# A change to a kernel

A Trainium2 kernel in raw Bass. Each change is traced through the code before it is run; then its result is given, and at the end why.

## The inputs

From the reference program:

~~~python
D_MODEL = 1024
BATCH = 1
SEQ = 1024
DEPTH = 1
D_MIX = D_MODEL
CONV_GROUPS = 4
CONV_WIDTH = D_MIX // 4
CONV_K = 3
SB_HEADS = 6
SB_HEAD_DIM = 64
SB_WIDTH = SB_HEADS * SB_HEAD_DIM
SB_BLOCK = 128
GLA_HEADS = 4
GLA_WIDTH = D_MIX - CONV_WIDTH - SB_WIDTH
GLA_DV = GLA_WIDTH // GLA_HEADS
GLA_DK = GLA_DV // 2
GLA_KEY_WIDTH = GLA_HEADS * GLA_DK
GLA_GATE_RANK = 16
GLA_GATE_NORM = 16.0
GLA_CHUNK = 64
PROJ_SIZES = (CONV_WIDTH, CONV_WIDTH, CONV_WIDTH,
              SB_WIDTH, SB_WIDTH, SB_WIDTH,
              GLA_KEY_WIDTH, GLA_KEY_WIDTH, GLA_WIDTH, GLA_WIDTH, GLA_GATE_RANK)
D_PROJ = 3 * CONV_WIDTH + 3 * SB_WIDTH + 2 * GLA_KEY_WIDTH + 2 * GLA_WIDTH + GLA_GATE_RANK
N_EXPERTS = 16
N_GROUPS = 4
EXPERTS_PER_GROUP = N_EXPERTS // N_GROUPS
TOP_K = 2
D_EXPERT = 512
ALPHA = (2 * DEPTH) ** 0.25
BETA = (8 * DEPTH) ** -0.25
LN_EPS = 1e-5
RMS_EPS = 1e-6
kernel_name = "hybrid_conv_sb_gla_grouped_moe_deepnorm"
_drawn_inputs = setup_inputs
def setup_inputs(seed: int = 0) -> dict:
    key = jax.random.key(seed)
    ks = jax.random.split(key, 20)
    f32 = jnp.float32
    nrm = lambda k, shape, s: jax.random.normal(k, shape, f32) * s
    x = nrm(ks[0], (BATCH, SEQ, D_MODEL), 1.0)
    w_in = nrm(ks[1], (DEPTH, D_MODEL, D_PROJ), D_MODEL ** -0.5)
    conv_w = nrm(ks[2], (DEPTH, CONV_K, CONV_WIDTH), CONV_K ** -0.5)
    conv_b = nrm(ks[3], (DEPTH, CONV_WIDTH), 0.01)
    gla_w_gate2 = nrm(ks[4], (DEPTH, GLA_GATE_RANK, GLA_KEY_WIDTH), GLA_GATE_RANK ** -0.5)
    gla_b_gate = nrm(ks[5], (DEPTH, GLA_KEY_WIDTH), 0.01)
    gla_norm_w = 1.0 + nrm(ks[6], (DEPTH, GLA_DV), 0.01)
    w_out = nrm(ks[7], (DEPTH, D_MIX, D_MODEL), D_MIX ** -0.5 * BETA)
    ln1_g = 1.0 + nrm(ks[8], (DEPTH, D_MODEL), 0.01)
    ln1_b = nrm(ks[9], (DEPTH, D_MODEL), 0.01)
    router_w = nrm(ks[10], (D_MODEL, N_EXPERTS), D_MODEL ** -0.5)
    router_bias = nrm(ks[11], (N_EXPERTS,), 0.01)
    w1 = nrm(ks[12], (DEPTH, N_EXPERTS, D_MODEL, D_EXPERT), D_MODEL ** -0.5)
    w3 = nrm(ks[13], (DEPTH, N_EXPERTS, D_MODEL, D_EXPERT), D_MODEL ** -0.5)
    w2 = nrm(ks[14], (DEPTH, N_EXPERTS, D_EXPERT, D_MODEL), D_EXPERT ** -0.5 * BETA)
    ln2_g = 1.0 + nrm(ks[15], (DEPTH, D_MODEL), 0.01)
    ln2_b = nrm(ks[16], (DEPTH, D_MODEL), 0.01)
    return {"x": x, "w_in": w_in, "conv_w": conv_w, "conv_b": conv_b,
            "gla_w_gate2": gla_w_gate2, "gla_b_gate": gla_b_gate, "gla_norm_w": gla_norm_w,
            "w_out": w_out, "ln1_g": ln1_g, "ln1_b": ln1_b,
            "router_w": router_w, "router_bias": router_bias,
            "w1": w1, "w3": w3, "w2": w2, "ln2_g": ln2_g, "ln2_b": ln2_b}
def setup_inputs(seed=0):
    import zlib
    import numpy as np
    out = dict(_drawn_inputs(seed))
    spreads = {}
    factors = {'conv_b': 6.544, 'gla_b_gate': 7.431, 'gla_norm_w': 5.377, 'ln2_g': 5.728, 'ln2_b': 5.715}
    for name, (base, spread) in spreads.items():
        noise = np.random.default_rng([zlib.crc32(name.encode()), seed]).standard_normal(out[name].shape)
        drawn = base * np.exp(spread * noise) if base else spread * noise
        out[name] = __import__('jax').numpy.asarray(drawn.astype(out[name].dtype))
    for name, factor in factors.items():
        out[name] = (out[name] * factor).astype(out[name].dtype)
    return out
~~~

## The kernel

This version passes the check below. Parts that the changes do not touch are left out, as marked.

~~~python
import math
import concourse.bass as bass
from concourse import mybir
from contextlib import ExitStack
F32, F32R, BF16 = mybir.dt.float32, mybir.dt.float32r, mybir.dt.bfloat16
I32, U32 = mybir.dt.int32, mybir.dt.uint32
ALU = mybir.AluOpType
ACT = mybir.ActivationFunctionType
AX = mybir.AxisListType
P = 128
D = 1024
T = 1024
NT = T // P
# ... lines 14 to 21 left out
OFF = {}
# ... lines 23 to 32 left out
ALPHA = 2 ** 0.25
# ... lines 34 to 71 left out
NE, NGRP = 16, 4
EPG = NE // NGRP
DE = 512
NF = DE // P
TW = 160
TR = TW - P
MAXPASS = -(-T // TW)
NROW = MAXPASS * NE * TW
NPIECE = 3 * NF
BIG = float(1 << 20)
def build(nc, I, out):
    ctx = ExitStack()
    with ctx:
        base = 16512
        def at(name, offset, shape, dt=F32):
            return nc.alloc_sbuf_tensor_at(name, shape, dt, offset=base + offset)
        def sem(name):
            return ctx.enter_context(nc.semaphore(name))
        K = 1024
# ... lines 91 to 105 left out
        R = 148 * K
# ... lines 107 to 134 left out
        pz = [ctx.enter_context(nc.psum_tensor(f"pz{i}", [P, 1024], F32)) for i in range(2)]
# ... lines 136 to 149 left out
        xres = at("xres", 88 * K, [P, 2, D])
        x1 = at("x1", 128 * K, [P, 2, D])
        x1T = at("x1T", 136 * K, [P, NK, P])
        lnp = at("lnp", 140 * K, [P, 2, D])
        SMALL = {F32: 4, U32: 4, I32: 4, BF16: 2}
        place = [R + 48 * K]
        def small(name, shape, dt=F32):
            place[0] += -place[0] % 32
            t = at(name, place[0], shape, dt)
            place[0] += math.prod(shape[1:]) * SMALL[dt]
            return t
        rw = small("rw", [P, NK, NE])
        rb = small("rb", [P, NE])
# ... lines 163 to 169 stand in the diff
        bna = small("bna", [P, 2])
        rst = small("rst", [P, 2])
        passes = small("passes", [P, MAXPASS - 1])
        pcmp = small("pcmp", [P, MAXPASS - 1])
        zidl = small("zidl", [P, NROW // P], U32)
        trib = small("trib", [P, P], BF16)
        oneb = small("oneb", [P, P], BF16)
        idxA = small("idxA", [P, 1], U32)
        idxB = small("idxB", [TR, 1], U32)
        cstat = small("cstat", [P, NT, 2, 6])
        cmv = small("cmv", [P, NT, 2])
        crs = small("crs", [P, NT, 2])
# ... lines 182 to 207 left out
        rr12 = small("rr12", [P, 2, NT])
# ... lines 209 to 211 left out
        er = at("er", R, [P, NPIECE, D])
        eh = at("eh", 0, [P, NPIECE, D], F32R)
        el = at("el", 48 * K, [P, NPIECE, D], F32R)
        xgA = rt("xgA", 6 * K, [P, D])
        xgB = rt("xgB", 10 * K, [TR, D])
# ... lines 217 to 219 left out
        sil = rt("sil", 24 * K + 5120, [P, 2, TW])
        hf = rt("hf", 24 * K + 6400, [P, NF, TW])
        h2 = rt("h2", 24 * K + 8960, [P, NF, 2 * TW], F32R)
# ... lines 223 to 230 stand in the diff
        x1_dram = nc.dram_tensor("x1_scratch", [T, D], F32).ap()
        y_dram = nc.dram_tensor("y_scratch", [NROW, D], F32).ap()
        idl_dram = nc.dram_tensor("slot_tokens", [NROW, 1], U32).ap()
        ob = [[pp[0][:, :], pp[1][:, :]], [pz[0][:, 0:512], pz[0][:, 512:1024]]]
        xb = [pa_[:, 0:2 * TW], po[:, 0:2 * TW]]
        names = ("xt_ps xt_hi xt_lo w_in0 w_in1 wg_in w_hi_ok w_lo_ok proj_ps proj_ev gg_ev "
                 "const_in const_ok gate_ps n_ok m_ok ge_ok gl_ok gsp_ok cs_ok gexp_ok gmul_ok dec_ok sc_ps kt_ps kteN_ok sT_ok "
                 "kv_ps st_ok o_ps gsq_ok gms_ok rstd_ok gy_ok gyT_ps gyT_ev gs_ok "
                 "z_ps zc_ok e_ok ln_ok sp_ok spm_ok sfx_ok arg_ok a_ok am_ok aT_ps aT_ev o_done o_ev conv_ok ggs_ok").split()
        names += [f"x_in{i}" for i in range(NT)]
# ... lines 241 to 247 stand in the diff
        block = ctx.enter_context(nc.Block())
        hs = [0, 64]
        def w_cols(n):
# ... lines 251 to 263 left out
        def load_expert(sp, j, e, first=False):
            b = NE * j + e
            for p in range(NPIECE):
                if not first:
                    sp.wait_ge(S["el_ok"], NPIECE * b - NPIECE + p + 1)
                if p < 2 * NF:
                    src = (w1v, w3v)[p % 2][:, bass.ds(e, 1), :, (p // 2) * P:(p // 2 + 1) * P]
                    dst = er[:, p:p + 1, :].rearrange("p e (k f) -> p e k f", k=NK)
                else:
# ... lines 273 to 285 stand in the diff
            with eng.Fori(1, NE - 1) as e:
                block(NE * j + e, True)
            block(NE * j + NE - 1, False)
        def first_block(b):
            return isinstance(b, int) and b == 0
        def norm_stats(dve, buf, s, src, n, done, i, read):
            dve.wait_ge(S[src], n)
            for h in range(2):
                dve.bn_stats(bns[:, h, :], buf[:, s, h * 512:h * 512 + 512]).then_inc(S[done], 1)
            dve.wait_ge(S[done], 4 * i + 2)
# ... lines 296 to 310 stand in the diff
            for i in range(NT):
                sp.dma_start(x_row[:, i, :], I["x"][0, i * P:(i + 1) * P, :]).then_inc(S[f"x_in{i}"], 16)
            sp.wait_ge(S["const_ok"], 5)
            for n in range(4):
                kind, hp = T_FIRST[n]
                src = OFF["g_q"] if kind == "gq" else OFF["g_k"]
                for h in range(2):
                    c0 = src + (2 * hp + h) * GLA_DK
# ... lines 319 to 340 left out
            for i in range(NT):
# ... lines 342 to 350 left out
                if i >= 1:
                    sp.wait_ge(S["x1_ok"], 3 * i)
                    sp.dma_start(x1_dram[(i - 1) * P:i * P, :], x1[:, (i - 1) % 2, :]).then_inc(S[f"x1_st{(i - 1) % 2}"], 16)
            sp.wait_ge(S["x1_ok"], 3 * NT)
# ... lines 355 to 369 stand in the diff
                if i < NT - 1:
                    sp.wait_ge(S["cfin_ok"], i + 1)
                else:
                    sp.wait_ge(S["clast_ok"], 1)
                sp.dma_start(out[0, i * P:(i + 1) * P, :], cx[:, i, :]).then_inc(S["out_st"], 16)
            sp.wait_ge(S["out_st"], 16 * NT)
        @block.gpsimd
        def _(pool):
# ... lines 378 to 423 left out
            for b in range(2):
# ... lines 425 to 427 left out
                for buf, ids in ((xgA, firstA), (xgB, firstB)):
                    pool.indirect_dma_start(buf[:, :], None, x1_dram, bass.IndirectOffsetOnAxis(ids[:, b:b + 1], 0)).then_inc(S["xg_in"], 16)
# ... lines 430 to 433 left out
            def gather(b):
                pool.dma_start(idxA[:, :], idl_dram[bass.ds(b * TW, P), :]).then_inc(S["idx_in"], 16)
                pool.dma_start(idxB[:, :], idl_dram[bass.ds(b * TW + P, TR), :]).then_inc(S["idx_in"], 16)
                pool.wait_ge(S["idx_in"], 32 * b - 32)
                pool.wait_ge(S["xtr_ps"], NF * b)
                pool.sem_inc(S["pool_go"], 1)
                pool.indirect_dma_start(xgA[:, :], None, x1_dram, bass.IndirectOffsetOnAxis(idxA[:, 0:1], 0)).then_inc(S["xg_in"], 16)
                pool.indirect_dma_start(xgB[:, :], None, x1_dram, bass.IndirectOffsetOnAxis(idxB[:, 0:1], 0)).then_inc(S["xg_in"], 16)
                pool.wait_ge(S["xg_in"], 32 * b + 32)
                pool.sem_inc(S["pool_go"], 1)
            def store(b):
                pool.wait_ge(S["yA0_ev"], b + 1)
                pool.wait_ge(S["yA1_ev"], b + 1)
                pool.dma_start(y_dram[bass.ds(b * TW, P), :], yA[:, :]).then_inc(S["y_out"], 16)
                pool.wait_ge(S["yB_ev"], 2 * b + 2)
                pool.dma_start(y_dram[bass.ds(b * TW + P, TR), :], yB[:, :]).then_inc(S["y_out"], 16)
            def pool_pass(j):
                if not isinstance(j, int):
                    gather(NE * j)
                    gather(NE * j + 1)
                with pool.Fori(2, NE) as e:
# ... lines 455 to 461 stand in the diff
                pool.memset(xgA[:, :], 0.0).then_inc(S["zrow_ok"], 1)
                pool.wait_ge(S["zrow_ok"], 1)
                with pool.Fori(NE * TW // P, NROW // P) as r:
                    pool.dma_start(y_dram[bass.ds(r * P, P), :], xgA[:, :]).then_inc(S["y_zero"], 16)
# ... lines 466 to 476 stand in the diff
                token_rows(y_dram[0:NE * TW, :])
# ... lines 478 to 484 stand in the diff
                rh, rl = rhs(k)
                pe.matmul(dst, lh, rh, start=(k == k_first), stop=False)
# ... lines 487 to 492 left out
        def _(pe):
# ... lines 494 to 526 left out
            for i in range(NT):
                pe.wait_ge(S[f"x_in{i}"], 16)
# ... lines 529 to 723 left out
            def pe_block(b, nxt):
                pe.wait_ge(S["xTl_ok"], 4 * b + 4)
                for f in range(NF):
                    if f >= 2 or not first_block(b):
                        pe.wait_ge(S["sum_ok"], 4 * b + f - 1)
                    if f == 1 and not first_block(b):
                        pe.wait_ge(S["yB_ev"], 2 * b)
                    for w in range(2):
                        p = 2 * f + w
                        bank = pz[f % 2][:, w * 512:w * 512 + 2 * TW]
                        pe.wait_ge(S["el_ok"], NPIECE * b + p + 1)
# ... lines 735 to 746 left out
                for f in range(NF):
                    pe.wait_ge(S["hl_ok"], 4 * b + f + 1)
                    pe.wait_ge(S["el_ok"], NPIECE * b + 2 * NF + f + 1)
# ... lines 750 to 755 left out
                if nxt:
                    x_transposes(b + 1, (2, 3))
                for f in range(NF):
                    for half in range(2):
                        w = slice(half * 512, half * 512 + 512)
                        pe.matmul(pz[1][0:2 * TR, w], h2[:, f, P:TW + TR], eh[:, 2 * NF + f, w],
                                  start=(f == 0), stop=False, skip_group_check=True)
                        last = pe.matmul(pz[1][0:TR, w], h2[:, f, P:TW], el[:, 2 * NF + f, w], start=False, stop=(f == NF - 1),
                                         skip_group_check=True)
                    last.then_inc(S["piece_done"], 1)
# ... lines 766 to 772 stand in the diff
            if n < CHUNK_F0:
                return FILL_N0 + NT * ((n - CHUNK_N0) // 3 + 1)
            return FILL_F0 + 2 * (n - CHUNK_F0) + 2
        def wait_raw(eng, n):
            if n < 4:
                eng.wait_ge(S["wg_in"], 16 * 9)
            else:
                eng.wait_ge(S[f"w_in{n % 2}"], 16 * ((n - 4) // 2 + 1))
        @block.scalar
        def _(act):
# ... lines 783 to 796 left out
            def split_hi(n):
# ... lines 798 to 802 left out
                act.activation(hi[:, s, :], raw_chunk(n), ACT.Copy).then_inc(S["w_hi_ok"], 1)
            def evac(f, dst, scale=1.0, cols=512):
                act.wait_ge(S["proj_ps"], f + 1)
                act.activation(dst, pp[f % 2][:, 0:cols], ACT.Copy, scale=scale).then_inc(S["proj_ev"], 1)
            for c in range(2 * NT):
                i, half = c // 2, c % 2
                act.wait_ge(S["xt_ps"], c + 1)
                act.activation(xT_hi[:, 4 * half:4 * half + 4, i * P:(i + 1) * P],
                               xt_bank[c % 4].rearrange("p (k t) -> p k t", k=4), ACT.Copy).then_inc(S["xt_hi"], 1)
# ... lines 812 to 821 left out
            def gate_steps(hp):
                act.wait_ge(S["m_ok"], hp + 1)
                act.activation(tB[:, :], tB[:, :], ACT.Exp).then_inc(S["ge_ok"], 1)
                act.wait_ge(S["ge_ok"], hp + 1)
                act.activation(tB[:, :], tB[:, :], ACT.Ln, bias=1.0).then_inc(S["gl_ok"], 1)
                yield
                act.wait_ge(S["cs_ok"], 17 * hp + 16)
                act.activation(tB[:, :], tA[:, :], ACT.Exp, scale=-1.0 / GATE_NORM).then_inc(S["gexp_ok"], 1)
                act.activation(tC[:, :], tA[:, :], ACT.Exp, scale=1.0 / GATE_NORM).then_inc(S["gexp_ok"], 1)
                yield
                act.wait_ge(S["cs_ok"], 17 * hp + 17)
                act.activation(tB[:, :], tB[:, :], ACT.Exp, scale=1.0 / GATE_NORM).then_inc(S["gexp_ok"], 1)
                act.activation(dec[:, hp, :], tA[:, :].rearrange("p (c t) -> p c t", t=GLA_C)[:, :, GLA_C - 1],
                               ACT.Exp, scale=-1.0 / GATE_NORM).then_inc(S["dec_ok"], 1)
# ... lines 836 to 850 left out
            for t in range(NT + 2):
                if t < NT:
# ... lines 853 to 855 left out
                    act.activation(kteN[:, :, :], kt_bank.rearrange("p (h c) -> p h c", h=2), ACT.Copy).then_inc(S["kteN_ok"], 1)
# ... lines 857 to 861 left out
                if t >= 2:
                    act.wait_ge(S["gyT_ps"], t - 1)
                    act.activation(mix[:, 5:8, (t - 2) * P:(t - 1) * P], po[:, 0:3 * P].rearrange("p (j t) -> p j t", j=3),
                                   ACT.Copy).then_inc(S["gyT_ev"], 1)
# ... lines 866 to 873 left out
            def softplus_of(u):
                W = (UNITS[u][1] + 1) * P
                act.wait_ge(S["zc_ok"], u + 1)
                act.activation(E[:, u % 2, 0:W], E[:, u % 2, 0:W], ACT.Exp).then_inc(S["e_ok"], 1)
                act.wait_ge(S["e_ok"], u + 1)
                act.activation(E[:, u % 2, 0:W], E[:, u % 2, 0:W], ACT.Ln, bias=1.0).then_inc(S["ln_ok"], 1)
            def weights_of(u):
                W = (UNITS[u][1] + 1) * P
                act.wait_ge(S["arg_ok"], u + 1)
                act.activation(SP[:, u % 2, 0:W], SP[:, u % 2, 0:W], ACT.Exp).then_inc(S["a_ok"], 1)
            def weights_out(u, half):
# ... lines 885 to 889 left out
                act.activation(aT[:, u % 2, lo:hi, :], pa_[:, 0:(hi - lo) * P].rearrange("p (j t) -> p j t", t=P),
                               ACT.Copy).then_inc(S["aT_ev"], 1)
# ... lines 892 to 903 left out
            def split_wo_hi(k):
# ... lines 905 to 907 left out
                act.activation(wo_hi[:, k, :], wo_raw[k % 4], ACT.Copy).then_inc(S["wo_hi_ok"], 1)
# ... lines 909 to 911 left out
            for u, (p, i, h) in enumerate(UNITS):
# ... lines 913 to 917 left out
                if h == 0 and u >= 2:
                    pp_, ii = UNITS[u - 1][0], UNITS[u - 1][1]
                    act.wait_ge(S["o_done"], u)
                    act.activation(mix[:, 2 + pp_, ii * P:(ii + 1) * P], po[:, 0:P], ACT.Copy).then_inc(S["o_ev"], 1)
# ... lines 922 to 931 left out
            def mix_hi(i):
# ... lines 933 to 938 left out
                act.activation(mixh[:, i % 2, :, :], mix[:, :, i * P:(i + 1) * P], ACT.Copy).then_inc(S["mixh_ok"], 1)
# ... lines 940 to 943 left out
            act.activation(mix[:, 2 + NPAIR - 1, (NT - 1) * P:NT * P], po[:, 0:P], ACT.Copy).then_inc(S["o_ev"], 1)
# ... lines 945 to 949 left out
            for i in range(NT + 2):
                if i + 1 < NT:
                    mix_hi(i + 1)
                if i >= 2:
# ... lines 954 to 956 left out
                    act.activation(x1T[:, :, :], pz[1][:, :].rearrange("p (k t) -> p k t", k=NK), ACT.Copy).then_inc(S["x1t_ev"], 1)
                if i < NT:
                    act.wait_ge(S["bn_ok"], 4 * i + 4)
                    act.activation(rst[:, 0:1], rst[:, 0:1], ACT.Ln).then_inc(S["lrs_ok"], 1)
                    act.wait_ge(S["lrs_ok"], 2 * i + 1)
                    act.activation(rst[:, 1:2], rst[:, 0:1], ACT.Exp, scale=-0.5).then_inc(S["lrs_ok"], 1)
            act.wait_ge(S["lg_ps"], NT)
            act.activation(rs[:, :, :], pa_[:, 0:NT * NE].rearrange("p (i e) -> p i e", e=NE), ACT.Exp, scale=-1.0).then_inc(S["rexp_ok"], 1)
            def piece_hi(b, p):
                act.wait_ge(S[f"e_in{p}"], 16 * b + 16)
                if not (isinstance(b, int) and b == 0):
                    act.wait_ge(S["piece_done"], NPIECE * b - NPIECE + p + 1)
                act.activation(eh[:, p, :], er[:, p, :], ACT.Copy).then_inc(S["eh_ok"], 1)
            def x_hi(b, rounds=range(4)):
# ... lines 971 to 976 stand in the diff
                    act.activation(cross[:, f % 2, :, :], pz[f % 2][:, :].rearrange("p (w c) -> p w c", w=2)[:, :, TW:2 * TW],
                                   ACT.Copy).then_inc(S["cross_ok"], 1)
                    if nxt and f < NF - 1:
# ... lines 980 to 982 left out
                    if nxt and f < NF - 1:
                        piece_hi(b + 1, 2 * f + 1)
                    act.wait_ge(S["h_ok"], 4 * b + f + 1)
                    act.activation(h2[:, f, 0:TW], hf[:, f, :], ACT.Copy).then_inc(S["hh_ok"], 1)
                if nxt:
                    x_hi(b + 1, (0, 1))
# ... lines 989 to 994 stand in the diff
                act.activation(yA[:, 512:], pp[1][:, :], ACT.Copy).then_inc(S["yA1_ev"], 1)
# ... lines 996 to 1001 stand in the diff
                for half in range(2):
                    act.activation(yBl[:, half * 512:half * 512 + 512], pz[1][TR:2 * TR, half * 512:half * 512 + 512], ACT.Copy)\
                        .then_inc(S["yBl_ok"], 1)
                if nxt:
                    piece_hi(b + 1, NPIECE - 1)
            def act_pass(j):
                b0 = NE * j
                if isinstance(j, int):
                    act.wait_ge(S["ob_ps"], 2 * NT)
                    act.wait_ge(S["res_ok"], 2 * NT)
                for p in range(NPIECE):
                    piece_hi(b0, p)
# ... lines 1014 to 1034 stand in the diff
                dve.wait_ge(S["w_hi_ok"], n + 1)
                hi, lo, s = slot_of(n)
                dve.tensor_tensor(lo[:, s, :], raw_chunk(n), hi[:, s, :].bitcast(F32), ALU.subtract)\
# ... lines 1038 to 1047 left out
            for hp in range(2):
                if hp == 1:
                    dve.wait_ge(S["dec_ok"], 1)
                for half in range(2):
                    dve.wait_ge(S["gate_ps"], 2 * hp + half + 1)
                    dve.tensor_scalar(tA[:, half * 512:half * 512 + 512], gate_bank[2 * hp + half], bg[:, hp:hp + 1], -1.0,
                                      ALU.add, ALU.mult).then_inc(S["n_ok"], 1)
# ... lines 1055 to 1059 left out
                for c in range(T // GLA_C):
                    cs = slice(c * GLA_C, (c + 1) * GLA_C)
                    dve.tensor_tensor_scan(tA[:, cs], tB[:, cs], zeros[:, :], 0.0, ALU.add, ALU.add).then_inc(S["cs_ok"], 1)
                dve.wait_ge(S["gate_ps"], 4)
                dve.wait_ge(S["gexp_ok"], 3 * hp + 1)
                dve.tensor_tensor(gq[:, hp, :], gq[:, hp, :], tB[:, :], ALU.mult).then_inc(S["gmul_ok"], 1)
                dve.wait_ge(S["gexp_ok"], 3 * hp + 2)
                dve.tensor_tensor(kin[:, hp, :], gk[:, hp, :], tC[:, :], ALU.mult).then_inc(S["gmul_ok"], 1)
# ... lines 1068 to 1075 left out
                dve.tensor_tensor(gk[:, hp, :], gk[:, hp, :], tB[:, :], ALU.mult).then_inc(S["gmul_ok"], 1)
            split_lo(CHUNK_N0 + 4)
            split_lo(CHUNK_N0 + 5)
            for t in range(NT):
                dve.wait_ge(S["gg_ev"], t + 1)
                dve.tensor_tensor(gg[:, t, :].rearrange("p (h d) -> p h d", h=GLA_H), gg[:, t, :].rearrange("p (h d) -> p h d", h=GLA_H),
                                  nw[:, :].unsqueeze(1).to_broadcast([P, GLA_H, GLA_DV]), ALU.mult).then_inc(S["ggs_ok"], 1)
                if t in (1, 3, 5):
                    split_lo(CHUNK_N0 + 6 + t // 2)
            for t in range(NT + 1):
                if t < NT:
# ... lines 1087 to 1089 left out
                    dve.tensor_tensor(sT[:, :, :, :], sc_banks,
                                      trimask[:, :].unsqueeze(1).unsqueeze(1).to_broadcast([P, 2, 2, P]), ALU.mult).then_inc(S["sT_ok"], 1)
                if t >= 1:
# ... lines 1093 to 1097 left out
                    dve.tensor_scalar(gms[:, 0:4], gms[:, 0:4], 1.0 / GLA_DV, RMS_EPS, ALU.mult, ALU.add).then_inc(S["gms_ok"], 1)
# ... lines 1099 to 1101 left out
                    dve.tensor_tensor(gy[:, :].rearrange("p (h d) -> p h d", h=GLA_H), pa_[:, 0:GLA_W].rearrange("p (h d) -> p h d", h=GLA_H),
                                      gms[:, 4:8].unsqueeze(2).to_broadcast([P, GLA_H, GLA_DV]), ALU.mult).then_inc(S["gs_ok"], 1)
                    dve.wait_ge(S["gs_ok"], c + 1)
                    dve.wait_ge(S["ggs_ok"], c + 1)
                    dve.tensor_tensor(gy[:, :], gy[:, :], gg[:, c, :], ALU.mult).then_inc(S["gy_ok"], 1)
                if t < NT:
                    dve.wait_ge(S["kv_ps"], t + 1)
                    for cc in range(2):
# ... lines 1110 to 1116 left out
                        for hp in range(2):
                            for h in range(2):
                                r = slice(hs[h], hs[h] + 64)
                                c_ = slice(h * GLA_DV, (h + 1) * GLA_DV)
                                dve.scalar_tensor_tensor(S_st[r, hp, (ch + 1) % 4, c_], S_st[r, hp, ch % 4, c_],
                                                         dec[r, hp, ch:ch + 1],
                                                         kv_bank[cc][r, hp * 192 + h * GLA_DV:hp * 192 + (h + 1) * GLA_DV],
                                                         ALU.mult, ALU.add).then_inc(S["st_ok"], 1)
# ... lines 1125 to 1129 left out
            def conv_step(ct, k):
# ... lines 1131 to 1137 left out
                if k == 0:
                    ins = dve.tensor_tensor(u_, u_, conv_in[:, 1, :], ALU.mult)
                elif k == 1:
                    ins = dve.tensor_scalar(y, u_, cw[:, 0, ct:ct + 1], cb[:, ct:ct + 1], ALU.mult, ALU.add)
                elif k < 4:
                    i = k - 1
                    ins = dve.scalar_tensor_tensor(y[:, i:], u_[:, :T - i], cw[:, i, ct:ct + 1], y[:, i:], ALU.mult, ALU.add)
                else:
                    ins = dve.tensor_tensor(y, y, conv_in[:, 2, :], ALU.mult)
# ... lines 1147 to 1189 left out
            for i in range(NT):
# ... lines 1191 to 1197 left out
                for half in range(2):
                    hsl = slice(half * 512, half * 512 + 512)
                    dve.wait_ge(S["ob_ps"], 2 * i + half + 1)
                    dve.scalar_tensor_tensor(x1[:, s, hsl], xres[:, s, hsl], ALPHA, ob[s][half], ALU.mult, ALU.add).then_inc(S["res_ok"], 1)
                norm_stats(dve, x1, s, "res_ok", 2 * i + 2, "bn_ok", i, "lrs_ok")
                dve.wait_ge(S["lrs_ok"], 2 * i + 2)
                dve.tensor_scalar(x1[:, s, :], x1[:, s, :], bna[:, 0:1], rst[:, 1:2], ALU.subtract, ALU.mult).then_inc(S["x1_ok"], 1)
# ... lines 1205 to 1210 left out
            def link(ins):
                step[0] += 1
                ins.then_inc(S["route_step"], 1)
                dve.wait_ge(S["route_step"], step[0])
# ... lines 1215 to 1224 left out
            dve.tensor_tensor(rpair[:, :, 0:3], rsel[:, :, 0:3], rsel[:, :, 1:4], ALU.add).then_inc(S["route_step"], 1)
            dve.tensor_tensor(rpair[:, :, 3:5], rsel[:, :, 0:2], rsel[:, :, 2:4], ALU.add).then_inc(S["route_step"], 1)
# ... lines 1227 to 1249 left out
            for b in range(2):
                dve.scalar_tensor_tensor(skey[:, b, :], rpos[:, 0:NT, b], 1.0, rmask[:, :, b], ALU.add, ALU.mult).then_inc(S["skey_ok"], 1)
# ... lines 1252 to 1255 left out
            for b in range(2):
                dve.wait_ge(S["sids_ps"], b + 1)
                for c, (bank, n, ids) in enumerate(((sids_bank[b][0], P, firstA), (sids_bank[b][1], TR, firstB))):
                    dve.tensor_copy(sids[0:n, 2 * b + c:2 * b + c + 1], bank[0:n, 0:1]).then_inc(S["sids_ok"], 1)
                    dve.wait_ge(S["sids_ok"], 2 * b + c + 1)
                    dve.scalar_tensor_tensor(ids[:, b:b + 1], bank[0:n, 1:2], float(P), sids[0:n, 2 * b + c:2 * b + c + 1],
                                             ALU.mult, ALU.add).then_inc(S["first_ok"], 1)
            link(dve.tensor_reduce(rmax[:, :], rpos[:, NT, :], AX.X, ALU.max))
            link(dve.tensor_scalar(pcmp[:, :], passes[:, :], rmax[:, 0:1], None, ALU.is_lt))
            link(dve.tensor_reduce(rnp[:, :], pcmp[:, :], AX.X, ALU.add))
            dve.tensor_scalar(npi[:, :], rnp[:, :], 1.0, None, ALU.add).then_inc(S["route_ok"], 1)
            link(dve.tensor_scalar(rtmp[:, :, :], rpos[:, 0:NT, :], float(TW), None, ALU.is_ge))
            for j in range(2, MAXPASS):
                link(dve.scalar_tensor_tensor(rtmp[:, :, :], rpos[:, 0:NT, :], float(j * TW), rtmp[:, :, :], ALU.is_ge, ALU.add))
            link(dve.tensor_tensor(rrow[:, :, :], rpos[:, 0:NT, :], bc(ecol[:, :], NT), ALU.add))
            link(dve.scalar_tensor_tensor(rrow[:, :, :], rtmp[:, :, :], float((NE - 1) * TW), rrow[:, :, :], ALU.mult, ALU.add))
# ... lines 1272 to 1277 stand in the diff
            link(dve.tensor_scalar(rr12[:, 1, :], rr12[:, 1, :], -1.0, None, ALU.add))
            dve.tensor_copy(rows_u[:, 1, :], rr12[:, 1, :]).then_inc(S["route_ok"], 1)
            for c in range(2):
                link(dve.tensor_tensor(rtmp[:, :, :], rrow[:, :, :], rr12[:, c, :].unsqueeze(2).to_broadcast([P, NT, NE]), ALU.is_equal))
                link(dve.tensor_tensor(rtmp[:, :, :], rtmp[:, :, :], rgate[:, :, :], ALU.mult))
                link(dve.tensor_reduce(g12[:, c, :], rtmp[:, :, :], AX.X, ALU.add))
            def piece_lo(b, p):
                dve.wait_ge(S["eh_ok"], NPIECE * b + p + 1)
                dve.tensor_tensor(el[:, p, :], er[:, p, :], eh[:, p, :].bitcast(F32), ALU.subtract).then_inc(S["el_ok"], 1)
            def x_lo(b, rounds=range(4)):
                for r in rounds:
# ... lines 1289 to 1294 stand in the diff
                    if f >= 2 or not first_block(b):
                        dve.wait_ge(S["h_ok"], 4 * b + f - 1)
                    dve.tensor_tensor(gu[:, f % 2, :, :], pz[f % 2][:, :].rearrange("p (w c) -> p w c", w=2)[:, :, 0:TW],
                                      cross[:, f % 2, :, :], ALU.add).then_inc(S["sum_ok"], 1)
                    if nxt and f < NF - 1:
                        piece_lo(b + 1, 2 * f)
                    dve.wait_ge(S["sil_ok"], 4 * b + f + 1)
                    dve.tensor_tensor(hf[:, f, :], sil[:, f % 2, :], gu[:, f % 2, 1, :], ALU.mult).then_inc(S["h_ok"], 1)
                    if nxt and f < NF - 1:
# ... lines 1304 to 1306 left out
                    dve.tensor_tensor(h2[:, f, TW:TW + TR], hf[:, f, P:], h2[:, f, P:TW].bitcast(F32), ALU.subtract).then_inc(S["hl_ok"], 1)
                if nxt:
                    x_lo(b + 1, (0, 1))
# ... lines 1310 to 1315 stand in the diff
                dve.tensor_copy(yA[:, 0:512], pp[0][:, :]).then_inc(S["yA0_ev"], 1)
# ... lines 1317 to 1322 stand in the diff
                                      yBl[:, half * 512:half * 512 + 512], ALU.add).then_inc(S["yB_ev"], 1)
                if nxt:
                    piece_lo(b + 1, NPIECE - 1)
            def dve_pass(j):
                b0 = NE * j
                for p in range(NPIECE):
                    piece_lo(b0, p)
# ... lines 1330 to 1359 stand in the diff
                    dve.wait_ge(S["cbn_ok"], 4 * i + 3)
                    dve.tensor_scalar(cmv[:, i, 1:2], cmv[:, i, 1:2], LN_EPS, None, ALU.add).then_inc(S["cbn_ok"], 1)
_INS = ["x", "w_in", "conv_w", "conv_b", "gla_w_gate2", "gla_b_gate", "gla_norm_w", "w_out", "ln1_g", "ln1_b",
# ... lines 1363 to 1377 left out
~~~

## The check

Each version is built for the chip and then run in the instruction-level simulator with its race detector on. The run must end, and the outputs must be finite and agree with the reference within bounds. A version can fail by a data race, a semaphore race, a deadlock, NaN or inf, wrong values, a read of memory that it has not written, or a refusal by the build. The simulator fills memory that was never written with NaN and refuses most reads of bytes that still belong to an earlier tile. The race detector takes semaphore waits and drains, with what follows from them, as order. Queue order serves between TensorE's matmuls and transposes, except in the row-tile case below; on another engine it does not order a compute instruction's write after an earlier compute instruction's read, whatever the distance. It also counts as data races, when nothing orders them, two engines on one PSUM bank and 32-partition quadrant, reads included; two matmuls from different row tiles of one tiling mode into one bank and quadrant; and two Pool instructions in which different Q7 cores both read or both write the same 16 partitions, the cores being counted from each operand's start partition. A wait on an engine's compute instruction covers its earlier compute instructions. Most reads of SBUF or PSUM bytes last written under another tensor's name are refused, padding included.

## Change 1, to the kernel above

~~~diff
--- before.py
+++ after.py
@@ -163,7 +163,7 @@
         rank0 = small("rank0", [P, EPG])
         ecol = small("ecol", [P, NE])
         tok = small("tok", [P, NT], U32)
-        rows_u = small("rows_u", [P, 2, NT], U32)
+        rows_u = small("rows_u", [P, 3, NT], U32)
         g12 = small("g12", [P, 2, NT])
         npi = small("npi", [P, 1], I32)
         bns = small("bns", [P, 2, 6])
@@ -223,8 +223,8 @@
         yA = rt("yA", 38 * K, [P, D])
         yB = rt("yB", 42 * K, [TR, D])
         yBl = rt("yBl", 46 * K, [TR, D])
-        cy1 = at("cy1", 0, [P, NT, D])
-        cy2 = at("cy2", 32 * K, [P, NT, D])
+        cy1 = at("cy1", R + 40 * K, [P, 2, D])
+        cy2 = at("cy2", 0, [P, NT, D])
         cx = at("cx", R, [P, NT, D])
         lnq = at("lnq", R + 32 * K, [P, 2, D])
         sids_bank = [[pp[0][:, 0:2], pp[1][:, 0:2]], [pz[0][:, 0:2], pz[0][:, 512:514]]]
@@ -241,7 +241,7 @@
         names += ("wo_in0 wo_in1 wo_in2 wo_in3 wo_hi_ok wo_lo_ok xr_in0 xr_in1 lnp_in mixh_ok mixl_ok ob_ps res_ok bn_ok lrs_ok x1_ok x1_st0 x1_st1 "
                   "x1t_ps x1t_ev lg_ps rexp_ok route_step mask_ok pos_ps route_ok tokc_ok idb_ok skey_ok oneh_ok sids_ps sids_ok first_ok idl_z idl_st0 idl_st1 idx_in pool_go zrow_ok y_zero xg_in "
                   "piece_done eh_ok el_ok cross_ok sum_ok sil_ok h_ok hh_ok hl_ok xtr_ps xTh_ok xTl_ok rowsA_ps yA0_ev yA1_ev yBl_ok yB_ev y_out "
-                  "cx_in lnq_in c1_ok c2_ok cres_ok cbn_ok clr_ok cnb_ok cnorm_ok cout_ok cgain_ok clast_ok cfin_ok out_st").split()
+                  "lnq_in c1_ok cq_ok cf_in0 cf_in1 gb_ok cres_ok cbn_ok clr_ok cnb_ok cnorm_ok cout_ok clast_ok cfin_ok out_st").split()
         names += [f"e_in{p}" for p in range(NPIECE)]
         names += [f"{n}{i}" for n in ("cg_in",) for i in range(NT)]
         S = {n: sem(n) for n in names}
@@ -273,13 +273,14 @@
                     src = w2v[:, bass.ds(e, 1), p - 2 * NF, :]
                     dst = er[:, p:p + 1, :]
                 sp.dma_start(dst, src).then_inc(S[f"e_in{p}"], 16)
-        def passes_of(eng, one_pass):
+        def passes_of(eng, one_pass, again):
             one_pass(0)
             eng.wait_ge(S["route_ok"], 3)
             n = eng.value_load(npi[0:1, 0:1], min_val=1, max_val=MAXPASS)
             with eng.If(n > 1):
                 with eng.Fori(1, n) as j:
                     one_pass(j)
+                again()
             return n
         def experts_of(eng, j, block):
             block(NE * j, True)
@@ -296,15 +297,9 @@
             dve.bn_aggr(bna[:, :], bns[:, :, :].rearrange("p a b -> p (a b)")).then_inc(S[done], 1)
             dve.wait_ge(S[done], 4 * i + 3)
             dve.tensor_scalar(rst[:, 0:1], bna[:, 1:2], LN_EPS, None, ALU.add).then_inc(S[done], 1)
-        POOL_GAIN = [i for i in range(NT - 1) if i % 3 != 2]
-        def gain_and_bias(pool, i):
+        def bias_out(pool, i):
             pool.wait_ge(S["lnq_in"], 32)
-            if i in POOL_GAIN:
-                pool.wait_ge(S["cnorm_ok"], i + 1)
-                pool.tensor_tensor(cx[:, i, :], cx[:, i, :], lnq[:, 0, :], ALU.mult).then_inc(S["cgain_ok"], 1)
-                pool.wait_ge(S["cgain_ok"], POOL_GAIN.index(i) + 1)
-            else:
-                pool.wait_ge(S["cout_ok"], i + 1 - sum(j <= i for j in POOL_GAIN))
+            pool.wait_ge(S["cout_ok"], i + 1)
             pool.tensor_tensor(cx[:, i, :], cx[:, i, :], lnq[:, 1, :], ALU.add).then_inc(S["cfin_ok"], 1)
         @block.sync
         def _(sp):
@@ -355,15 +350,20 @@
             sp.dma_start(x1_dram[(NT - 1) * P:NT * P, :], x1[:, (NT - 1) % 2, :]).then_inc(S[f"x1_st{(NT - 1) % 2}"], 16)
             with sp.Fori(1, NE) as e:
                 load_expert(sp, 0, e)
+            for i in range(NT):
+                sp.wait_ge(S["el_ok"], NPIECE * (NE - 1) + i + 1)
+                sp.dma_start(cx[:, i, :], x1_dram[i * P:(i + 1) * P, :]).then_inc(S[f"x_in{i}"], 16)
+            sp.wait_ge(S["el_ok"], NPIECE * NE)
             sp.wait_ge(S["route_ok"], 3)
             npass = sp.value_load(npi[0:1, 0:1], min_val=1, max_val=MAXPASS)
             with sp.If(npass > 1):
+                sp.wait_ge(S["cq_ok"], NT)
                 with sp.Fori(1, npass) as j:
                     with sp.Fori(0, NE) as e:
                         load_expert(sp, j, e)
-            sp.wait_ge(S["el_ok"], npass * (NPIECE * NE))
-            for i in range(NT):
-                sp.dma_start(cx[:, i, :], x1_dram[i * P:(i + 1) * P, :]).then_inc(S["cx_in"], 16)
+                sp.wait_ge(S["el_ok"], npass * (NPIECE * NE))
+                for i in range(NT):
+                    sp.dma_start(cx[:, i, :], x1_dram[i * P:(i + 1) * P, :]).then_inc(S[f"x_in{i}"], 16)
             for a, name in enumerate(("ln2_g", "ln2_b")):
                 sp.dma_start(lnq[:, a, :], I[name][0].partition_broadcast(P)).then_inc(S["lnq_in"], 16)
             for i in range(NT):
@@ -455,7 +455,17 @@
                     gather(NE * j + e)
                     store(NE * j + e - 2)
                 store(NE * j + NE - 2)
+                if isinstance(j, int):
+                    first_rows()
                 store(NE * j + NE - 1)
+            def first_rows():
+                pool.wait_ge(S["el_ok"], NPIECE * NE)
+                pool.wait_ge(S["y_out"], 32 * (NE - 1))
+                for i in range(NT):
+                    if i >= 2:
+                        pool.wait_ge(S["cq_ok"], i - 1)
+                    pool.indirect_dma_start(cy1[:, i % 2, :], None, y_dram[0:(NE - 1) * TW, :], bass.IndirectOffsetOnAxis(rows_u[:, 2, i:i + 1], 0))\
+                        .then_inc(S[f"cf_in{i % 2}"], 16)
             pool_pass(0)
             npass = pool.value_load(npi[0:1, 0:1], min_val=1, max_val=MAXPASS)
             with pool.If(npass > 1):
@@ -466,11 +476,17 @@
                 pool.wait_ge(S["y_zero"], 16 * ((NROW - NE * TW) // P))
                 with pool.Fori(1, npass) as j:
                     pool_pass(j)
+                pool.wait_ge(S["y_out"], npass * (32 * NE))
+                pool.sem_inc(S["pool_go"], 1)
+                for i in range(NT):
+                    if i >= 1:
+                        pool.wait_ge(S["cq_ok"], NT + i)
+                    pool.indirect_dma_start(cy1[:, 0, :], None, y_dram, bass.IndirectOffsetOnAxis(rows_u[:, 0, i:i + 1], 0))\
+                        .then_inc(S["cf_in0"], 16)
             def token_rows(src):
                 for i in range(NT):
-                    for c, buf in ((0, cy1), (1, cy2)):
-                        pool.indirect_dma_start(buf[:, i, :], None, src, bass.IndirectOffsetOnAxis(rows_u[:, c, i:i + 1], 0))\
-                            .then_inc(S[f"cg_in{i}"], 16)
+                    pool.indirect_dma_start(cy2[:, i, :], None, src, bass.IndirectOffsetOnAxis(rows_u[:, 1, i:i + 1], 0))\
+                        .then_inc(S[f"cg_in{i}"], 16)
             pool.wait_ge(S["y_out"], npass * (32 * NE))
             pool.sem_inc(S["pool_go"], 1)
             with pool.If(npass < 2):
@@ -478,7 +494,7 @@
             with pool.If(npass > 1):
                 token_rows(y_dram)
             for i in range(NT - 1):
-                gain_and_bias(pool, i)
+                bias_out(pool, i)
         def mm3(pe, dst, k_first, k_last, lhs, rhs, ks):
             for k in ks:
                 lh, ll = lhs(k)
@@ -766,7 +782,7 @@
             def pe_pass(j):
                 x_transposes(NE * j, range(4))
                 experts_of(pe, j, pe_block)
-            passes_of(pe, pe_pass)
+            passes_of(pe, pe_pass, lambda: None)
         def last_fill(n):
             if n < CHUNK_N0:
                 return 2 * n + 2
@@ -971,6 +987,14 @@
                 for r in rounds:
                     act.wait_ge(S["xtr_ps"], 4 * b + r + 1)
                     act.activation(xT2[:, 2 * r:2 * r + 2, 0, :], xb[r % 2].rearrange("p (d t) -> p d t", d=2), ACT.Copy).then_inc(S["xTh_ok"], 1)
+            def first_rows(tiles):
+                for i in tiles:
+                    act.wait_ge(S[f"cf_in{i % 2}"], 16 * (i // 2 + 1))
+                    act.activation(cy1[:, i % 2, :], cy1[:, i % 2, :], ACT.Copy, scale=g12[:, 0, i:i + 1]).then_inc(S["c1_ok"], 1)
+            def first_rows_again():
+                for i in range(NT):
+                    act.wait_ge(S["cf_in0"], 16 * (NT // 2 + i + 1))
+                    act.activation(cy1[:, 0, :], cy1[:, 0, :], ACT.Copy, scale=g12[:, 0, i:i + 1]).then_inc(S["c1_ok"], 1)
             def act_block(b, nxt):
                 for f in range(NF):
                     act.wait_ge(S["piece_done"], NPIECE * b + 2 * f + 2)
@@ -989,6 +1013,8 @@
                     piece_hi(b + 1, 2 * NF - 2)
                     piece_hi(b + 1, 2 * NF - 1)
                     x_hi(b + 1, (2, 3))
+                elif isinstance(b, int):
+                    first_rows(range(5))
                 act.wait_ge(S["rowsA_ps"], 2 * b + 2)
                 if not first_block(b):
                     act.wait_ge(S["y_out"], 32 * b)
@@ -996,6 +1022,8 @@
                 if nxt:
                     for p in range(2 * NF, NPIECE - 1):
                         piece_hi(b + 1, p)
+                elif isinstance(b, int):
+                    first_rows(range(5, NT))
                 act.wait_ge(S["piece_done"], NPIECE * b + NPIECE)
                 if not first_block(b):
                     act.wait_ge(S["yB_ev"], 2 * b)
@@ -1014,21 +1042,23 @@
                     if p == 5:
                         x_hi(b0)
                 experts_of(act, j, act_block)
-            passes_of(act, act_pass)
+            passes_of(act, act_pass, first_rows_again)
             act.preload_act_table_set("natural_log_exp_and_others")
+            act.wait_ge(S["lnq_in"], 32)
+            act.activation(pz[0][:, :], lnq[:, 0, :], ACT.Copy).then_inc(S["gb_ok"], 1)
             for i in range(NT + 1):
-                if i < NT:
-                    act.wait_ge(S[f"cg_in{i}"], 32)
-                    act.activation(cy1[:, i, :], cy1[:, i, :], ACT.Copy, scale=g12[:, 0, i:i + 1]).then_inc(S["c1_ok"], 1)
                 if i >= 1:
                     c = i - 1
-                    act.wait_ge(S["cbn_ok"], 4 * c + 4)
-                    act.activation(crs[:, c, 1:2], cmv[:, c, 1:2], ACT.Ln).then_inc(S["clr_ok"], 1)
-                    act.wait_ge(S["clr_ok"], 2 * c + 1)
-                    act.activation(crs[:, c, 0:1], crs[:, c, 1:2], ACT.Exp, scale=-0.5).then_inc(S["clr_ok"], 1)
                     act.wait_ge(S["cnb_ok"], c + 1)
                     act.activation(cx[:, c, :], cx[:, c, :], ACT.Identity, bias=crs[:, c, 1:2], scale=crs[:, c, 0:1])\
                         .then_inc(S["cnorm_ok"], 1)
+                if i < NT:
+                    act.wait_ge(S["cbn_ok"], 4 * i + 4)
+                    act.activation(crs[:, i, 1:2], cmv[:, i, 1:2], ACT.Ln).then_inc(S["clr_ok"], 1)
+                    act.wait_ge(S["clr_ok"], 2 * i + 1)
+                    act.activation(crs[:, i, 0:1], crs[:, i, 1:2], ACT.Exp, scale=-0.5).then_inc(S["clr_ok"], 1)
+                if i == 0:
+                    act.activation(pz[1][:, :], lnq[:, 1, :], ACT.Copy).then_inc(S["gb_ok"], 1)
         @block.vector
         def _(dve):
             def split_lo(n):
@@ -1272,6 +1302,7 @@
             link(dve.scalar_tensor_tensor(rtmp[:, :, :], rrow[:, :, :], -BIG, rmask[:, :, :], ALU.add, ALU.mult))
             link(dve.tensor_reduce(rr12[:, 0, :], rtmp[:, :, :], AX.X, ALU.min))
             link(dve.tensor_scalar(rr12[:, 0, :], rr12[:, 0, :], BIG, None, ALU.add))
+            link(dve.tensor_scalar(rows_u[:, 2, :], rr12[:, 0, :], float((NE - 1) * TW - 1), None, ALU.min))
             dve.tensor_copy(rows_u[:, 0, :], rr12[:, 0, :]).then_inc(S["route_ok"], 1)
             link(dve.scalar_tensor_tensor(rtmp[:, :, :], rrow[:, :, :], 1.0, rmask[:, :, :], ALU.add, ALU.mult))
             link(dve.tensor_reduce(rr12[:, 1, :], rtmp[:, :, :], AX.X, ALU.max))
@@ -1289,6 +1320,17 @@
                     dve.wait_ge(S["xTh_ok"], 4 * b + r + 1)
                     dve.tensor_tensor(xT2[:, 2 * r:2 * r + 2, 1, :], xb[r % 2].rearrange("p (d t) -> p d t", d=2),
                                       xT2[:, 2 * r:2 * r + 2, 0, :].bitcast(F32), ALU.subtract).then_inc(S["xTl_ok"], 1)
+            def first_rows(tiles):
+                for i in tiles:
+                    dve.wait_ge(S["c1_ok"], i + 1)
+                    dve.wait_ge(S[f"x_in{i}"], 32)
+                    dve.scalar_tensor_tensor(cx[:, i, :], cx[:, i, :], ALPHA, cy1[:, i % 2, :], ALU.mult, ALU.add).then_inc(S["cq_ok"], 1)
+            def first_rows_again():
+                for i in range(NT):
+                    dve.wait_ge(S["c1_ok"], NT + i + 1)
+                    dve.wait_ge(S[f"x_in{i}"], 48)
+                    dve.scalar_tensor_tensor(cx[:, i, :], cx[:, i, :], ALPHA, cy1[:, 0, :], ALU.mult, ALU.add).then_inc(S["cq_ok"], 1)
+                dve.wait_ge(S["cq_ok"], 2 * NT)
             def dve_block(b, nxt):
                 for f in range(NF):
                     dve.wait_ge(S["cross_ok"], 4 * b + f + 1)
@@ -1310,6 +1352,8 @@
                     piece_lo(b + 1, 2 * NF - 2)
                     piece_lo(b + 1, 2 * NF - 1)
                     x_lo(b + 1, (2, 3))
+                if not nxt and isinstance(b, int):
+                    first_rows(range(5))
                 dve.wait_ge(S["rowsA_ps"], 2 * b + 1)
                 if not first_block(b):
                     dve.wait_ge(S["y_out"], 32 * b)
@@ -1317,6 +1361,8 @@
                 if nxt:
                     for p in range(2 * NF, NPIECE - 1):
                         piece_lo(b + 1, p)
+                elif isinstance(b, int):
+                    first_rows(range(5, NT))
                 for half in range(2):
                     dve.wait_ge(S["yBl_ok"], 2 * b + half + 1)
                     dve.tensor_tensor(yB[:, half * 512:half * 512 + 512], pz[1][0:TR, half * 512:half * 512 + 512],
@@ -1330,30 +1376,30 @@
                     if p == 5:
                         x_lo(b0)
                 experts_of(dve, j, dve_block)
-            passes_of(dve, dve_pass)
-            for i in range(NT + 1):
-                if i >= 1:
+            passes_of(dve, dve_pass, first_rows_again)
+            dve.wait_ge(S["cq_ok"], NT)
+            for i in range(NT + 2):
+                if i < NT:
+                    dve.wait_ge(S[f"cg_in{i}"], 16)
+                    dve.scalar_tensor_tensor(cx[:, i, :], cy2[:, i, :], g12[:, 1, i:i + 1], cx[:, i, :], ALU.mult, ALU.add).then_inc(S["cres_ok"], 1)
+                if 1 <= i <= NT:
                     c = i - 1
                     dve.wait_ge(S["clr_ok"], 2 * c + 2)
                     dve.scalar_tensor_tensor(crs[:, c, 1:2], cmv[:, c, 0:1], -1.0, crs[:, c, 0:1], ALU.mult, ALU.mult).then_inc(S["cnb_ok"], 1)
                 if i < NT:
-                    dve.wait_ge(S["c1_ok"], i + 1)
-                    dve.scalar_tensor_tensor(cy1[:, i, :], cy2[:, i, :], g12[:, 1, i:i + 1], cy1[:, i, :], ALU.mult, ALU.add).then_inc(S["c2_ok"], 1)
-                    dve.wait_ge(S["c2_ok"], i + 1)
-                    dve.wait_ge(S["cx_in"], 16 * NT)
-                    dve.scalar_tensor_tensor(cx[:, i, :], cx[:, i, :], ALPHA, cy1[:, i, :], ALU.mult, ALU.add).then_inc(S["cres_ok"], 1)
                     dve.wait_ge(S["cres_ok"], i + 1)
                     for h in range(2):
                         dve.bn_stats(cstat[:, i, h, :], cx[:, i, h * 512:h * 512 + 512]).then_inc(S["cbn_ok"], 1)
-                if i >= 1:
+                if i >= 2:
+                    c = i - 2
                     if c == 0:
-                        dve.wait_ge(S["lnq_in"], 32)
+                        dve.wait_ge(S["gb_ok"], 1)
                     dve.wait_ge(S["cnorm_ok"], c + 1)
-                    if c not in POOL_GAIN:
-                        dve.tensor_tensor(cx[:, c, :], cx[:, c, :], lnq[:, 0, :], ALU.mult).then_inc(S["cout_ok"], 1)
+                    dve.tensor_tensor(cx[:, c, :], cx[:, c, :], pz[0][:, :], ALU.mult).then_inc(S["cout_ok"], 1)
                     if c == NT - 1:
-                        dve.wait_ge(S["cout_ok"], NT - len(POOL_GAIN))
-                        dve.tensor_tensor(cx[:, c, :], cx[:, c, :], lnq[:, 1, :], ALU.add).then_inc(S["clast_ok"], 1)
+                        dve.wait_ge(S["gb_ok"], 2)
+                        dve.wait_ge(S["cout_ok"], NT)
+                        dve.tensor_tensor(cx[:, c, :], cx[:, c, :], pz[1][:, :], ALU.add).then_inc(S["clast_ok"], 1)
                 if i < NT:
                     dve.wait_ge(S["cbn_ok"], 4 * i + 2)
                     dve.bn_aggr(cmv[:, i, :], cstat[:, i, :, :].rearrange("p a b -> p (a b)")).then_inc(S["cbn_ok"], 1)
~~~

### Trace

1. The hunks, in order.
   - `rows_u` grows to `[P, 3, NT]`, which adds 32 bytes per partition.
   - `cy1` becomes two slots at `R + 40K`, and `cy2` moves to offset 0.
   - Semaphores `cx_in`, `c2_ok`, `cgain_ok` go; `cq_ok`, `cf_in0`, `cf_in1`, `gb_ok` come.
   - `passes_of` gains `again()` inside the If.
   - `gain_and_bias` becomes `bias_out`.
   - SP loads `cx` early on `x_in{i}`, and again when `npass > 1`.
   - Pool gets `first_rows` before `store(15)`, a repeat gather in the If, and `token_rows` for `cy2` only.
   - PE passes an empty `again`.
   - ACT gets `first_rows`, its repeat, copies of `lnq` into `pz[0]` and `pz[1]`, and a reordered tail.
   - DVE gets `rows_u[:, 2]`, `first_rows`, its repeat, and a tail over `NT + 2` trips.

2. Space. One piece is 4 KiB, so `er` covers R..R+48K. `cx` lies on pieces 0-7, `lnq` on 8-9, and `cy1` on 10-11, ending exactly where `small` begins. `cy2` covers 0..32K, which is `eh` pieces 0-7. The `small` total cannot be formed from the printed lines, and its growth is 32 bytes. The semaphore count grows by one.

3. Is `er` piece i finished when SP loads `cx[:, i]`? The wait is `el_ok >= 180 + i + 1`. `piece_lo(15, p)` runs during block 14 in ascending order: 0-5 in the f loop, then 6, 7, 8-10, and 11. Each waits for `eh_ok`, so ACT's read of the piece is also over. For i=0 the value is 181, for i=7 it is 188, each exactly that piece. Experts 1-15 were all loaded before this loop. This closes.

4. Is `x_in{i}` now ambiguous? PE waits for 16 at the start. The second DMA is issued only after `el_ok` 181. That follows ACT's `piece_done` waits on PE, which come after PE's `x_in` waits. DVE then waits for 32, and 48 in the repeat. The repeat load is behind `cq_ok >= NT`, which follows DVE's waits for 32. Each target names one DMA.

5. `x1_dram` is read by these loads. Pool's own gathers for earlier blocks read arbitrary rows of it, and the waits for their stores are in left-out lines. The `el_ok` chain of block 14 passes through those gathers by `xg_in`, so nothing printed weakens the order.

6. Pool `first_rows`. It waits for `el_ok >= 192`, so pieces 10 and 11 are consumed before `cy1` is written. It then waits for `y_out >= 480`. Stores 0..14 are the only ones issued by then, 15*32 = 480, so the wait means all landed. The source slice is rows 0..2399, and `store(15)` writes 2400..2559, which is disjoint.

7. Can the index be wrong? `rows_u[:, 2]` is min(row, 15*160-1 = 2399). With one pass a token's two experts differ, so its lower row belongs to an expert at most 14 and is at most 2399, making the clamp inert. With more passes the clamp may yield a wrong but written and finite row, and `again()` recomputes all of it from reloaded `cx` and the full `y_dram` with `rows_u[:, 0]`. The write sits in a `link`, before `route_ok` 3, and Pool's `yA0_ev` and `el_ok` waits on DVE cover it. `g12` is also finished before DVE's block instructions, which ACT waits on.

8. Slots of `cy1`. Gathers 0 and 1 go out at once on `cf_in0` and `cf_in1`. Gather 2 waits for `cq_ok` 1, after DVE read slot 0. Gather 7 waits for 6, so tile 5 is finished. ACT waits for 16, 16, 32, ..., 64, and no two DMAs on one semaphore are in flight together. In the repeat ACT waits for 16*(4+i+1), from 80 to 192; gather i waits for `cq_ok >= 8 + i` from i=1 on. Both close.

9. Is there a cycle in block 15? Pool holds `store(15)` until gather 7, which needs `cq_ok` 6. ACT does tiles 0-4 before its `rowsA_ps` wait, and DVE does the same. Both then write `yA` behind `y_out >= 480`, already satisfiable without `store(15)`. Tiles 5-7 come next, before `yBl`. Gather 5 needs `cq_ok` 4, and DVE reached 5. The block 15 results that ACT and DVE wait for ahead of these tiles need nothing that Pool issues in or after `first_rows`. `store(14)`, ahead of it, needs `yB_ev` 30, made in block 14. There is no cycle.

10. The indirect gathers in `first_rows` follow waits directly, while `gather` places `sem_inc(pool_go)` between. Is that needed? The printed `pool_go` increments follow waits with register-valued counts; here the counts are constants. The Trainium skill does not say more, and a completed wait is the order required.

11. Multi-pass path. SP waits for `cq_ok >= 8` before reloading `er`, so `cx` and `cy1` are read and their DMAs landed. After `el_ok >= npass*192` it reloads `cx`. Pool waits for `y_out >= npass*512` before overwriting piece 10 as `cy1`. DVE ends with a wait for 16. The bytes are rewritten under the name that reads them each time.

12. `cy2` over `eh`. Gathers wait for the full `y_out`, hence `yB_ev`, `yBl_ok` and PE's last `piece_done`. PE's reads are over. `cg_in{i}` now receives 16, and DVE waits for 16.

13. PSUM. ACT writes `pz[0]` after `lnq_in` 32. Its last readers were DVE's `gu` sum and ACT's `cross` at f=2; ACT then waited for `h_ok`, which follows both. `pz[1]` is written at i=0 after `cbn_ok` 4, a DVE instruction later than the `yB` adds, which waited for `yBl_ok`; this also orders ACT's write behind its own read. Meanwhile DVE reads only `pz[0]`, in other banks, until `gb_ok` 2. The PSUM page (the Trainium skill) permits fp32 writes by ScalarE and one PSUM input on VectorE. Each DVE operation has one. A two-bank elementwise read stands in the kernel; a two-bank write is new, and the one-bank limit is stated for matmuls.

14. Tail by hand. DVE i=0: `cres_ok` 1, `cbn_ok` 1-4. ACT i=0: `clr_ok` 1, 2, then `gb_ok` 2. DVE i=1: `clr_ok` 2, `cnb_ok` 1. ACT i=1: `cnorm_ok` 1, and its `cx[:, 0]` rewrite follows the statistics reads through `cbn_ok`. DVE i=2: `cout_ok` 1. DVE i=8 gives `cnb_ok` 8 and handles tile 6; ACT i=8 gives `cnorm_ok` 8; DVE i=9 gives `cout_ok` 8, then `clast_ok`. Pool adds bias to tiles 0-6 on `cout_ok` i+1, and SP stores on `cfin_ok` i+1. Before tile 0, `cq_ok >= NT` orders DVE's in-place update. The sum ALPHA*x1 + g1*y1 + g2*y2 is the former one, reordered.

15. No fault was found in the printed lines. The riskiest access is the early gather into `cy1` over `er` pieces 10 and 11 while block 15 runs; `pool.wait_ge(S["el_ok"], NPIECE * NE)` closes it, with `cq_ok` guarding slot reuse. Remaining doubt lies in left-out lines and the two-bank ACT write. The forecast is a pass.

Verdict before the run: it passes the check (chance of passing: 85 in 100).

### Result

The version passed the check. It also gave the right result on a Trainium2 chip.

## Why change 1 passed

A near version failed with a data race:

~~~text
RaceCondition: Single-core race (core 0)
WRITE(pz1) without proper synchronization with prior op READ(pz1) which is Activation instruction #947, but this WRITE is only synchronized with Activation instructions through #944.
Prior Instruction I-7154 : ACT Activation wait:S[yB_ev]>=30 out=[dt.float32@yBl_157_set:[[1024, 32], [1, 512]]] in=[dt.float32@pz1_set+32768:[[1024, 32], [1, 512]], 0, 1, 0] func=ActivationFunctionType.Copy  update:S[yBl_ok]++1
Current Instruction I-7625 : ACT Activation wait:S[yB_ev]>=2 out=[dt.float32@pz1_set:[[1024, 128], [1, 1024]]] in=[dt.float32@lnq_161_set+1024:[[2048, 128], [1, 1024]], 0, 1, 0] func=ActivationFunctionType.Copy  update:S[gb_ok]++1
~~~

From that version to this one:

~~~diff
--- before.py
+++ after.py
@@ -1047,6 +1047,4 @@
             act.wait_ge(S["lnq_in"], 32)
             act.activation(pz[0][:, :], lnq[:, 0, :], ACT.Copy).then_inc(S["gb_ok"], 1)
-            act.wait_ge(S["yB_ev"], 2)
-            act.activation(pz[1][:, :], lnq[:, 1, :], ACT.Copy).then_inc(S["gb_ok"], 1)
             for i in range(NT + 1):
                 if i >= 1:
@@ -1060,4 +1058,6 @@
                     act.wait_ge(S["clr_ok"], 2 * i + 1)
                     act.activation(crs[:, i, 0:1], crs[:, i, 1:2], ACT.Exp, scale=-0.5).then_inc(S["clr_ok"], 1)
+                if i == 0:
+                    act.activation(pz[1][:, :], lnq[:, 1, :], ACT.Copy).then_inc(S["gb_ok"], 1)
         @block.vector
         def _(dve):
@@ -1394,8 +1394,9 @@
                     c = i - 2
                     if c == 0:
-                        dve.wait_ge(S["gb_ok"], 2)
+                        dve.wait_ge(S["gb_ok"], 1)
                     dve.wait_ge(S["cnorm_ok"], c + 1)
                     dve.tensor_tensor(cx[:, c, :], cx[:, c, :], pz[0][:, :], ALU.mult).then_inc(S["cout_ok"], 1)
                     if c == NT - 1:
+                        dve.wait_ge(S["gb_ok"], 2)
                         dve.wait_ge(S["cout_ok"], NT)
                         dve.tensor_tensor(cx[:, c, :], cx[:, c, :], pz[1][:, :], ALU.add).then_inc(S["clast_ok"], 1)
~~~

The easiest place to break is the new write of `pz[1][:, :]` by ACT. In block 15 ACT reads that tensor in the `yBl` copies, and DVE reads it in the `yB` adds. The near version guarded the write with `act.wait_ge(S["yB_ev"], 2)`, a value already reached after block 0. Its message names the pair: the block 15 copy (`wait:S[yB_ev]>=30`, reading `pz1_set+32768`, the first half) and the new write, synchronized only through Activation #944 while the read is #947. By the check's stated rule, queue order on ACT does not order a write after an earlier read.

Here the copy stands at `if i == 0:`, behind `act.wait_ge(S["cbn_ok"], 4 * i + 4)`. DVE increments `cbn_ok` only after its block 15 adds, and those waited for `yBl_ok` up to 2*15+2 = 32. Both ACT reads and both DVE reads are therefore covered. `dve.wait_ge(S["gb_ok"], 2)` then orders DVE's bias read after the write. `pz[0]` was already safe: its last ACT and DVE reads come before the `h_ok` that ACT waited on.

The early gathers into `cy1` hold through `el_ok` 192, `y_out` 480 and `cq_ok`.

The trace in hindsight. The forecast was right. Step 13 decided it: it took the `pz[1]` write through `cbn_ok` 4 back to the `yB` adds and `yBl_ok`, exactly the link the near version lacked. Step 15 ranked the `cy1` gather as riskiest, while the near version broke at `pz[1]`. Recounted: `el_ok` 181 to 188, `y_out` 480, `cf_in0` 80 to 192, `cout_ok` 8 all agree with the code. The result settles the doubt about ACT writing 1024 fp32 columns over two banks: the simulator accepted it and the chip run came out right. Step 2 left the `small` total open, and the build settles it. Step 5 leaned on left-out lines, and step 10 on a guess about why `pool_go` is used. Whether either run took the multi-pass path of steps 8 and 11 is not shown.

To carry over. When a finished PSUM tensor is reused by the engine that last read it, check that the wait before the new write reaches that engine's last read in the last block; a count already met after block 0 orders nothing later.
